# A change to a kernel

A Trainium2 kernel in raw Bass. Each change is traced through the code before it is run; then its result is given, and at the end why.

## The inputs

From the reference program:

~~~python
D_MODEL = 1024
BATCH = 1
SEQ = 256
DEPTH = 2
HEAD_DIM = 64
MLA_HEADS = 8
MLA_Q_RANK = 256
MLA_KV_RANK = 128
MLA_NOPE = 64
MLA_ROPE = 32
MLA_V = 64
DSA_HEADS = 4
IDX_HEADS = 8
IDX_DIM = 32
DSA_TOPK_MAX = 256
DIL_CONFIGS = ((128, 1), (512, 4), (2048, 16))
DIL_HEADS = 4
MIX_WIDTH = (MLA_HEADS + DSA_HEADS + DIL_HEADS) * HEAD_DIM
ROPE_THETA = 500000.0
ROT_HEAD_DIMS = HEAD_DIM // 4
ROT_IDX_DIMS = IDX_DIM // 4
Q_BLOCK = 128
N_GROUPS = 4
EXPERTS_PER_GROUP = 8
TOP_K_IN_GROUP = 2
EXPERT_HIDDEN = 256
DEEPNORM_ALPHA = (2.0 * DEPTH) ** 0.25
DEEPNORM_BETA = (8.0 * DEPTH) ** -0.25
LN_EPS = 1e-5
RMS_EPS = 1e-6
NEG_INF = -1e30
IN_SPLITS = (MLA_Q_RANK, MLA_KV_RANK, MLA_ROPE,
             DSA_HEADS * HEAD_DIM, HEAD_DIM, HEAD_DIM,
             IDX_HEADS * IDX_DIM, IDX_DIM, IDX_HEADS,
             3 * len(DIL_CONFIGS) * DIL_HEADS * HEAD_DIM)
IN_COLS = sum(IN_SPLITS)
GRID_W = 64
CTX_LEN = 256
N_MIXERS = 3
D_FF = 4 * D_MODEL
GLA_HEADS = 4
def setup_inputs(seed=0):
    out = dict(first_inputs(seed))
    for name, value in second_inputs(seed + 1).items():
        if name != "x":
            out[name + "_2"] = value
    return out
def setup_inputs(seed=0):
    import zlib
    import numpy as np
    out = dict(_drawn_inputs(seed))
    spreads = {}
    factors = {'mla_q_norm': 8.0,
     'mla_kv_norm': 8.0,
     'router_group_b': 8.0,
     'router_expert_b': 7.84,
     'gla_b_a2_2': 5.053,
     'gla_norm_2': 23.309,
     'ssd_conv_b_2': 8.0,
     'ssd_d_2': 8.0,
     'ssd_norm_2': 27.277}
    for name, (base, spread) in spreads.items():
        noise = np.random.default_rng([zlib.crc32(name.encode()), seed]).standard_normal(out[name].shape)
        drawn = base * np.exp(spread * noise) if base else spread * noise
        out[name] = __import__('jax').numpy.asarray(drawn.astype(out[name].dtype))
    for name, factor in factors.items():
        out[name] = (out[name] * factor).astype(out[name].dtype)
    return out
~~~

## The kernel

This version passes the check below. Parts that the changes do not touch are left out, as marked.

~~~python
import math
from contextlib import ExitStack
import numpy as np
import concourse.bass as bass
from concourse import mybir
F32 = mybir.dt.float32
F32R = mybir.dt.float32r
I32 = mybir.dt.int32
ALU = mybir.AluOpType
ACT = mybir.ActivationFunctionType
AX = mybir.AxisListType.X
P = 128
D = 1024
KT = D // P
# ... lines 15 to 18 left out
LN_EPS, RMS_EPS = 1e-5, 1e-6
# ... lines 20 to 27 left out
CHUNK = 512
# ... lines 29 to 72 left out
def bc(ap, axis, n):
    v = ap.unsqueeze(axis)
    shape = list(v.shape)
    shape[axis] = n
    return v.broadcast_to(shape)
# ... lines 78 to 85 left out
    def bank(self, key):
        return self.at[key][0]
    def claim(self, eng, key, l=0, step=0):
        b, i = self.at[key]
        eng.wait_ge(self.empty[b], l * self.uses[b] + (i + 1) + step)
    def filled(self, eng, key, l=0, step=0):
        b, i = self.at[key]
        eng.wait_ge(self.full[b], l * self.uses[b] + (i + 2) + step)
    def read(self, eng, key, l=0, step=0):
        b, i = self.at[key]
        eng.wait_ge(self.empty[b], l * self.uses[b] + (i + 2) + step)
    def fill_done(self, ins, key):
        ins.then_inc(self.full[self.at[key][0]], 1)
# ... lines 99 to 102 left out
    keys = [("xT", t, h) for t in range(TT) for h in range(2)]
# ... lines 104 to 142 left out
def block1(nc, io, c, X, dram_ada):
    with ExitStack() as ctx:
        place = [ctx]
        def sb(name, shape, dt=F32):
            return place[0].enter_context(nc.sbuf_tensor(name, shape, dt))
        def sem(name):
            return ctx.enter_context(nc.semaphore(name))
        ident, tab = c["ident"], c["tab"]
        bank = c["banks"]
# ... lines 152 to 156 left out
        MX = sb("MX", [P, 12, 4])
        SM = sb("SM", [P, 12, 4])
        ST = sb("ST", [P, 64])
# ... lines 160 to 234 left out
        sq_in, sq_out = sem("a_var"), sem("a_std")
# ... lines 236 to 642 left out
            def copy(l, key, dst, src, func=ACT.Copy):
                r.filled(act, key, l)
                r.read_done(nc.scalar.activation(dst, src, func), key)
# ... lines 646 to 765 left out
        def _(v):
# ... lines 767 to 785 left out
            def layer_norm(l, nth, ready):
                v.drain()
                for t in range(TT):
                    for j in range(2):
                        nc.vector.bn_stats(BN[:, t, j, :], X[:, t, j * 512:(j + 1) * 512])
                v.drain()
                for t in range(TT):
                    nc.vector.bn_aggr(MV[:, t, :], BN[:, t, :, :].rearrange("p a b -> p (a b)"))
                v.drain()
                nc.vector.tensor_scalar(ST[:, 8:10], MV[:, :, 1], LN_EPS, None, ALU.add).then_inc(sq_in, 1)
                v.wait_ge(ln_in, l * 64 + 32 * (nth - 1))
                v.nop(nofuse=True)
                for t in range(TT):
                    nc.vector.scalar_tensor_tensor(X[:, t, :], X[:, t, :], MV[:, t, 0:1], LN[:, 0, :], ALU.subtract, ALU.mult)
                v.wait_ge(sq_out, 3 * l + nth)
                v.nop(nofuse=True)
                nc.vector.reciprocal(ST[:, 12:14], ST[:, 10:12])
                v.drain()
                for t in range(TT):
                    nc.vector.scalar_tensor_tensor(X[:, t, :], X[:, t, :], ST[:, 12 + t:13 + t], LN[:, 1, :],
                                                   ALU.mult, ALU.add).then_inc(ready, 1)
# ... lines 807 to 911 left out
            with v.Fori(0, DEPTH, 1) as l:
# ... lines 913 to 919 left out
                nc.vector.tensor_scalar(ST[:, 0:4], ST[:, 0:4], RMS_EPS, None, ALU.add).then_inc(sq_in, 1)
                v.wait_ge(sq_out, 3 * l + 1)
# ... lines 922 to 970 left out
                for u in range(12):
# ... lines 972 to 979 left out
                    if u == 9:
# ... lines 981 to 984 left out
                        nc.vector.tensor_tensor(DW[:, 0], bc(DW[:, 2, :, 0, :], 2, 3),
                                                MX[:, 4:10, :].rearrange("p (g t) h -> p t g h", g=3), ALU.subtract).then_inc(dilm, 1)
# ... lines 987 to 1012 left out
                nc.vector.tensor_tensor(XL[:], X.rearrange("p t (n k) -> p t k n", k=KT), XH[:].bitcast(F32), ALU.subtract).then_inc(xl_done, 1)
# ... lines 1014 to 1022 left out
                nc.vector.tensor_tensor(RT[:, 1, :, 0:GROUPS], lg, bc(ST[:, 28:30], 2, GROUPS), ALU.subtract).then_inc(rexp_in, 1)
# ... lines 1024 to 1036 left out
                nc.vector.tensor_tensor(ST[:, 18:20], ST[:, 28:30], ST[:, 16:18], ALU.subtract).then_inc(rexp_in, 1)
# ... lines 1038 to 1083 left out
def setup(nc, io, c, X):
    ident, snake, ramp, tab = c["ident"], c["snake"], c["ramp"], c["tab"]
    with ExitStack() as ctx:
        def sb(name, shape, dt=F32):
            return ctx.enter_context(nc.sbuf_tensor(name, shape, dt))
# ... lines 1089 to 1144 left out
def constants(nc, ctx):
    def sb(name, shape):
        return ctx.enter_context(nc.sbuf_tensor(name, shape, F32))
# ... lines 1148 to 1151 left out
SLOTS = 2
NEGCLAMP = 43.0
GH, GK, GV, GR = 4, 128, 256, 16
GDK, GDV = 512, 1024
GLA_IN = 2 * GDK + 2 * GDV + 2 * GR
# ... lines 1157 to 1166 left out
        self.src, self.width, self.last = src, width, last
# ... lines 1168 to 1176 left out
def plan_block2(full, empty):
    r = Ring(full, empty)
    keys = []
    def turned(tag):
        return [("uT", tag, k) for k in range(KT)]
    def plan_ffn(i):
        nt = 4 if i == 0 else 2
        sums = 0
        for kind, b, *rest in mlp_steps():
            if kind == "f1":
                r.plan(("f1", i, 4 * b + rest[0]), rest[0] % (2 if nt == 4 else 4))
            elif rest[1] == 1 and (nt == 4 or b == NB - 1):
                for t in range(nt):
# ... lines 1190 to 1205 stand in the diff
    plan_ffn(0)
    keys = [("cw",)] + turned("m1")
    conv = []
    for m in range(NX + 2 * SG_ + 1):
        if m < NX + 2 * SG_:
            conv.append(("sc", m))
# ... lines 1212 to 1227 left out
    keys = [("yT", j) for j in range(8)] + [("sy", n, t) for n in range(2) for t in range(2)] + turned("f1")
# ... lines 1229 to 1232 left out
def plan_chunks(io):
    def cols(name, c0, c1, r0=0, lead=0):
        w = io[name][lead]
        return w[r0:r0 + D, c0:c1].rearrange("(k p) n -> p k n", p=P)
    out = {}
    def add(key, src, last):
        out[key] = Stage(src, src.shape[2], last)
    def ffn(i):
        nt = 4 if i == 0 else 2
        for q, (kind, b, *rest) in enumerate(mlp_steps()):
            if q % 4 == 0:
                split = 64 * i + q + 4
                if kind == "f1":
# ... lines 1246 to 1254 stand in the diff
    for n in range(2):
        add(("gy", n), cols("gla_w_out_2", n * CHUNK, (n + 1) * CHUNK), ("gy", n, 3))
    ffn(0)
    for n in range(8):
        add(("sc", n), cols("ssd_w_in_2", S_X + n * CHUNK, S_X + (n + 1) * CHUNK), ("sc", 4 * n + 3))
# ... lines 1260 to 1277 left out
def block2(nc, io, c, XA, dram_cum, dram_ada):
    with ExitStack() as ctx:
        def sb(name, shape, dt=F32):
            return ctx.enter_context(nc.sbuf_tensor(name, shape, dt))
        def sem(name):
            return ctx.enter_context(nc.semaphore(name))
        ident, snake, bank = c["ident"], c["snake"], c["banks"]
# ... lines 1285 to 1287 left out
        UT = sb("UT", [P, KT, 2 * SEQ])
        W = sb("W", [P, SLOTS, KT, CHUNK])
# ... lines 1290 to 1294 left out
        ST = sb("ST2", [P, 96])
        BN = sb("BN2", [P, 4, 2, 6])
        MV = sb("MV2", [P, 4, 2])
        ARENA = 26624
        with ExitStack() as mlp:
            def ml(name, shape, dt=F32R):
                return mlp.enter_context(nc.sbuf_tensor(name, shape, dt))
# ... lines 1302 to 1308 left out
        with ExitStack() as conv:
            for name, n in (("ahead_of_XHI", 14336), ("XHI", 4096), ("ahead_of_PHI", 5120), ("PHI", 3072)):
                part = conv.enter_context(nc.sbuf_tensor(name, [P, n], F32R))
# ... lines 1312 to 1314 left out
        A_ = sb("ARENA", [P, ARENA])
# ... lines 1316 to 1321 left out
        QD = carve(2048).rearrange("p (h n) -> p h n", h=GH)
        KD = carve(2048).rearrange("p (h n) -> p h n", h=GH)
        V = carve(4096).rearrange("p (t n) -> p t n", t=4)
        G = carve(4096).rearrange("p (t n) -> p t n", t=4)
        lg = carve(4096)
        LG = lg.rearrange("p (h z n) -> p h z n", h=GH, z=2)
        OT = lg.rearrange("p (h t n) -> p h t n", h=GH, t=4)
        HAT = carve(4096).rearrange("p (b z a n) -> p b z a n", b=2, z=2, a=2)
        KTOK = carve(2048).rearrange("p (b z c n) -> p b z c n", b=2, z=2, c=4)
        AM = carve(1024).rearrange("p (b n) -> p b n", b=2)
        S = carve(512).rearrange("p (z n) -> p z n", z=2)
        TRI = carve(256).rearrange("p (z n) -> p z n", z=2)
# ... lines 1334 to 1341 stand in the diff
        CDL = carve(2048).rearrange("p (g n) -> p g n", g=SG_)
        XTOK = carve(8192).rearrange("p (t n) -> p t n", t=4)
# ... lines 1344 to 1347 left out
        SEG = carve(4096).rearrange("p (j z h n) -> p j z h n", j=2, z=2, h=4)
# ... lines 1349 to 1356 left out
        CW = A_[:, o + 3088:o + 3280].rearrange("p (m k) -> p m k", k=6)
# ... lines 1358 to 1388 left out
        gn_in = sem("b_gate_weights")
# ... lines 1390 to 1392 left out
        sums_in = sem("b_sum_matrices")
        mb_in = sem("b_ada_gains")
# ... lines 1395 to 1401 stand in the diff
        st_rdy = sem("b_states")
        o_rdy = sem("b_gla_out")
# ... lines 1404 to 1438 left out
        def _(sp):
# ... lines 1440 to 1442 left out
            for n, key in enumerate(order):
# ... lines 1444 to 1451 left out
                for half in range(2):
                    if key[0] == "f2":
                        dst = rows_view(n % SLOTS)[:, 2 * half:2 * half + 2, :]
                        src = chunks[key].src[:, 2 * half:2 * half + 2, :]
                    else:
                        dst = W[:, n % SLOTS, 4 * half:4 * half + 4, 0:chunks[key].width]
                        src = chunks[key].src[:, 4 * half:4 * half + 4, :]
                    sp.dma_start(dst, src).then_inc(landed[n % SLOTS], 16)
        @block.gpsimd
        def _(pool):
# ... lines 1462 to 1473 left out
            def gains_load(i):
                if i:
                    pool.wait_ge(x_rdy, 2)
                for a in range(2):
                    for s in range(2 if i == 0 else 1):
# ... lines 1479 to 1485 stand in the diff
            for k in range(SCONV):
                pool.dma_start(CVR[k:k + 1, :], io["ssd_conv_w_2"][0, k:k + 1, :]).then_inc(conv_in, 16)
# ... lines 1488 to 1506 left out
        def _(pe):
            pe.wait_ge(start, 1)
            def weights(key):
                n = number[key]
                pe.wait_ge(landed[n % SLOTS], 32 * (n // SLOTS + 1))
                return W[:, n % SLOTS]
            def mm(key, cols, lhs, rhs, start=True, stop=True, rows=P):
                return nc.tensor.matmul(bank[r.bank(key)][0:rows, cols[0]:cols[1]], lhs, rhs, start=start, stop=stop)
            def turn(key, j, src):
# ... lines 1516 to 1525 stand in the diff
                        else:
                            last = turn(key, t, src(t, k))
                    r.fill_done(last, key)
            def x_tile(t, k):
                return XA[:, t, k * P:(k + 1) * P]
            def out_tile(t, k):
# ... lines 1532 to 1535 left out
            def across(key, w, m, n0, n1, rows=P):
                r.claim(pe, key)
                for k in range(KT):
                    last = mm(key, (0, n1 - n0), w[:, k, m[0]:m[1]], UT[:, k, n0:n1], k == 0, k == KT - 1, rows=m[1] - m[0])
                r.fill_done(last, key)
            def along(key, w, t, width):
                r.claim(pe, key)
                for k in range(KT):
                    last = mm(key, (0, width), UT[:, k, t * P:(t + 1) * P], w[:, k, 0:width], k == 0, k == KT - 1)
                r.fill_done(last, key)
            def ffn(i, nt, nth):
# ... lines 1547 to 1549 left out
                for q, (kind, b, *rest) in enumerate(STEPS_F):
# ... lines 1551 to 1565 left out
                    for t in range(nt):
# ... lines 1567 to 1576 left out
                        if last_block and kp == 1:
                            r.fill_done(last, key)
                    if not (last_block and kp == 1):
                        last.then_inc(sum_used, 1)
# ... lines 1581 to 1613 stand in the diff
                    key = ("kT", h, z)
                    r.claim(pe, key)
                    for ch in range(4):
                        last = turn(key, ch, HAT[:, h % 2, z, 1, ch * P:(ch + 1) * P])
                    r.fill_done(last, key)
                for z in range(2):
                    key = ("A", h, z)
                    r.claim(pe, key)
                    for ch in range(4):
                        sl = slice(ch * P, (ch + 1) * P)
# ... lines 1624 to 1633 stand in the diff
                for n in range(3):
                    key = ("kvs", h, n)
                    r.claim(pe, key)
                    for z in range(2):
# ... lines 1638 to 1646 stand in the diff
                    for j in range(2):
                        ch = 2 * s + j
                        cols = (j * GV, (j + 1) * GV)
# ... lines 1650 to 1661 stand in the diff
                for t in range(4):
                    along(("gy", n, t), w, t, CHUNK)
# ... lines 1664 to 1700 left out
            for s in range(2):
                for it in range(2):
                    for z in range(2):
                        terms = [jt for jt in range(2) if (jt <= it if z == 0 else jt >= it)]
# ... lines 1705 to 1780 left out
        def _(act):
            act.wait_ge(start, 1)
            def copy(key, dst, src, func=ACT.Copy, **kw):
                r.filled(act, key)
                r.read_done(nc.scalar.activation(dst, src, func, **kw), key)
            def turned(tag, nt, lay, kind):
                for k in range(KT):
                    key = ("uT", tag, k)
                    b = bank[r.bank(key)]
                    r.filled(act, key)
                    if kind is None:
                        last = nc.scalar.activation(UT[:, k, 0:nt * P], b[:, 0:nt * P], ACT.Copy)
                    else:
                        for s in range(nt // 2):
                            last = nc.scalar.activation(UT[:, k, s * SEQ:(s + 1) * SEQ], b[:, s * SEQ:(s + 1) * SEQ], ACT.Identity,
                                                        bias=acols[:, lay, kind, k, s:s + 1], scale=acols[:, lay, kind + 1, k, s:s + 1])
                    r.read_done(last, key)
            def turned_split(tag, nt, lay, kind, high):
                for k in range(KT):
# ... lines 1800 to 1802 left out
                    for dst in (UT, high):
                        for s in range(nt // 2):
                            last = nc.scalar.activation(dst[:, k, s * SEQ:(s + 1) * SEQ], b[:, s * SEQ:(s + 1) * SEQ], ACT.Identity,
                                                        bias=acols[:, lay, kind, k, s:s + 1], scale=acols[:, lay, kind + 1, k, s:s + 1])
                    r.read_done(last, key)
            def high_parts(i):
                for q, (kind, b, *rest) in enumerate(STEPS_F):
                    if q % 4 == 0:
                        n = number[(kind, i, b)]
                        act.wait_ge(landed[n % SLOTS], 32 * (n // SLOTS + 1))
# ... lines 1813 to 1836 stand in the diff
                nc.scalar.activation(hat[:, 0], hat[:, 0], ACT.Exp)
# ... lines 1838 to 1867 stand in the diff
            def conv_high(m):
                n = number[("sc", m // 4)]
# ... lines 1870 to 1873 left out
                nc.scalar.activation(PHI[:, m % 3], W[:, n % SLOTS, :, (m % 4) * P:(m % 4 + 1) * P], ACT.Copy).then_inc(conv_hi, 1)
            conv_high(0)
            conv_high(1)
            for m in range(NX + 2 * SG_ + 1):
                if m + 2 < NX + 2 * SG_:
                    conv_high(m + 2)
                if m >= 1:
# ... lines 1881 to 1885 left out
                    bias = CW[:, q, 5:6]
                    if q < NX:
                        nc.scalar.activation(XD[:, q % 2, :].rearrange("p (s n) -> p s n", s=2), acc, ACT.Silu, bias=bias).then_inc(xd_rdy, 1)
                    elif q < NX + SG_:
                        nc.scalar.activation(BDL[:, q - NX, :], acc[:, 0, :], ACT.Silu, bias=bias)
                        nc.scalar.activation(XD[:, q % 2, SEQ:2 * SEQ], acc[:, 1, :], ACT.Silu, bias=bias).then_inc(xd_rdy, 1)
                    else:
                        nc.scalar.activation(CDL[:, q - NX - SG_, :], acc[:, 0, :], ACT.Silu, bias=bias).then_inc(xd_rdy, 1)
# ... lines 1894 to 1911 left out
            nc.scalar.activation(DROW[:, 1, :], DROW[:, 1, :], ACT.Exp).then_inc(sp_out, 1)
# ... lines 1913 to 1916 left out
            nc.scalar.activation(EC[:], CUM[:, 0:2, :], ACT.Exp).then_inc(ec_out, 1)
# ... lines 1918 to 1922 left out
            for g in range(SG_):
# ... lines 1924 to 1927 left out
                for jt in range(2):
                    act.wait_ge(seg_rdy, 2 * g + jt + 1)
                    for z in range(2):
                        i0, i1 = (jt * P, SEQ) if z == 0 else (0, (jt + 1) * P)
                        for h in range(4):
                            col = z * SH + 4 * g + h
# ... lines 1934 to 1947 stand in the diff
            def residual(name, args, nt, a):
                v.wait_ge(mb_in, 64 if name == "gy" else 96)
                for n in range(2):
                    sl = slice(n * CHUNK, (n + 1) * CHUNK)
# ... lines 1952 to 1958 left out
            def layer_norm(nth, nsq, nt):
                v.drain()
                for t in range(nt):
                    for j in range(2):
                        nc.vector.bn_stats(BN[:, t, j, :], XA[:, t, j * 512:(j + 1) * 512])
                v.drain()
                for t in range(nt):
                    nc.vector.bn_aggr(MV[:, t, :], BN[:, t, :, :].rearrange("p a b -> p (a b)"))
                v.drain()
                nc.vector.tensor_scalar(ST[:, 0:nt], MV[:, 0:nt, 1], LN_EPS, None, ALU.add).then_inc(sq_in, 1)
                v.wait_ge(ln_in, 32 * nth)
                for t in range(nt):
                    nc.vector.scalar_tensor_tensor(XA[:, t, :], XA[:, t, :], MV[:, t, 0:1], LNP[:, 0, :], ALU.subtract, ALU.mult)
                v.wait_ge(sq_out, nsq)
                nc.vector.reciprocal(ST[:, 32:32 + nt], ST[:, 16:16 + nt])
                v.drain()
                for t in range(nt):
                    nc.vector.scalar_tensor_tensor(XA[:, t, :], XA[:, t, :], ST[:, 32 + t:33 + t], LNP[:, 1, :], ALU.mult, ALU.add)
                v.drain().then_inc(x_rdy, 1)
            def ffn(i, nt):
                for k in range(KT):
                    r.read(v, ("uT", f"f{i}", k))
                    nc.vector.tensor_tensor(UL[:, k, 0:nt * P], UT[:, k, 0:nt * P], UH[:, k, 0:nt * P].bitcast(F32),
                                            ALU.subtract).then_inc(ul_done, 1)
                def low_part(q):
                    v.wait_ge(hi_done, 64 * i + q + 1)
                    nc.vector.tensor_tensor(piece_view(WPL, q), piece_src(i, q), piece_view(WPH, q).bitcast(F32),
                                            ALU.subtract).then_inc(lo_done, 1)
# ... lines 1987 to 2001 left out
                def sums(b, n):
                    if nt == 2 and b < NB - 1:
                        return
                    sl = slice(n * CHUNK, (n + 1) * CHUNK)
# ... lines 2006 to 2014 left out
                for q, (kind, b, *rest) in enumerate(STEPS_F):
                    if q + 2 < len(STEPS_F):
                        low_part(q + 2)
                    if kind == "f1":
# ... lines 2019 to 2024 stand in the diff
            def gate_logits(h):
                for z in range(2):
                    key = ("gl", h, z)
# ... lines 2028 to 2048 stand in the diff
                    cu = cum.rearrange("p (c n) -> p c n", c=4)
                    f = ST[:, 40 + 24 * (h % 2) + 12 * z:52 + 24 * (h % 2) + 12 * z]
                    if z == 1:
                        nc.vector.tensor_tensor(L, L, cum, ALU.subtract)
# ... lines 2053 to 2060 left out
                    nc.vector.tensor_tensor(f[:, 8:12], f[:, 0:4], f[:, 4:8], ALU.subtract)
                    nc.vector.scalar_tensor_tensor(cu, cu, 1.0 / GATE_NORM, bc(f[:, 4:8], 2, P), ALU.mult, ALU.subtract)
                    v.drain()
                    nc.vector.tensor_scalar(hat[:, z, 0, :], cum, NEGCLAMP, None, ALU.min)
# ... lines 2065 to 2070 stand in the diff
                    nc.vector.tensor_tensor(hat[:, z, 1, :], hat[:, z, 1, :], KD[:, h, :], ALU.mult)
                v.drain().then_inc(hats, 1)
            def attn_mask(h):
                am = AM[:, h % 2].rearrange("p (c n) -> p c n", c=4)
                tmp = LG[:, h, 0, :].rearrange("p (c n) -> p c n", c=4)
                for z, dst in ((0, am), (1, tmp)):
                    key = ("A", h, z)
                    r.filled(v, key)
                    r.read_done(nc.vector.tensor_tensor(dst, bank[r.bank(key)][:, :].rearrange("p (c n) -> p c n", c=4),
                                                        bc(TRI[:, z, :], 1, 4), ALU.mult), key)
                v.drain()
                nc.vector.tensor_tensor(am, am, tmp, ALU.add).then_inc(am_rdy, 1)
            STEPS = ((2, 3), (3, 2), (0, 1))
            def states(h):
                for n in range(3):
                    key = ("kvs", h, n)
                    r.filled(v, key)
                    b = bank[r.bank(key)]
                    for z in range(2):
                        f = ST[:, 40 + 24 * (h % 2) + 12 * z:52 + 24 * (h % 2) + 12 * z]
                        ch = STEPS[n][z]
                        kv = b[:, z * GV:(z + 1) * GV]
                        if n == 0:
                            last = nc.vector.tensor_scalar(S[:, z, :], kv, f[:, 8 + ch:9 + ch], None, ALU.mult)
                        else:
                            nc.vector.tensor_scalar(S[:, z, :], S[:, z, :], f[:, ch:ch + 1], None, ALU.mult)
                            v.drain()
                            last = nc.vector.scalar_tensor_tensor(S[:, z, :], kv, f[:, 8 + ch:9 + ch], S[:, z, :], ALU.mult, ALU.add)
                    r.read_done(last, key)
                    v.drain()
# ... lines 2101 to 2147 stand in the diff
            r.read(v, ("cw",))
            for k in range(KT):
                r.read(v, ("uT", "m1", k))
                nc.vector.tensor_tensor(XLO[:, k], UT[:, k], XHI[:, k].bitcast(F32), ALU.subtract).then_inc(x_low, 1)
            def conv_low(m):
                w = (slice(None), number[("sc", m // 4)] % SLOTS, slice(None), slice((m % 4) * P, (m % 4 + 1) * P))
                v.wait_ge(conv_hi, m + 1)
                nc.vector.tensor_tensor(WLO[w], W[w], PHI[:, m % 3].bitcast(F32), ALU.subtract).then_inc(conv_lo, 1)
# ... lines 2156 to 2176 left out
            nc.vector.tensor_tensor(UT[:], XLO[:].bitcast(F32), XHI.bitcast(F32), ALU.add).then_inc(x_whole, 1)
# ... lines 2178 to 2188 left out
            nc.vector.tensor_tensor(DA[:], DT[:], bc(DROW[:, 1, :], 1, 4), ALU.mult).then_inc(da_rdy, 1)
# ... lines 2190 to 2267 left out
            for g in range(SG_):
                r.read(v, ("sz", g // 2, g % 2))
            Y = XTOK[:, 0:2, :]
            nc.vector.tensor_tensor(Y, Y, Z, ALU.mult)
            v.drain()
            for t in range(2):
# ... lines 2274 to 2280 stand in the diff
            for t in range(2):
# ... lines 2282 to 2290 stand in the diff
_SECOND = ["c_2", "ctx_2", "c_ctx_2", "ada_w_2", "ada_b_2", "ln_g_2", "ln_b_2", "ffn_w1_2", "ffn_w2_2",
           "gla_w_in_2", "gla_w_a2_2", "gla_b_a2_2", "gla_norm_2", "gla_w_out_2", "ssd_w_in_2", "ssd_conv_w_2",
           "ssd_conv_b_2", "ssd_dt_bias_2", "ssd_a_log_2", "ssd_d_2", "ssd_norm_2", "ssd_w_out_2"]
# ... lines 2294 to 2318 left out
    arrays, io = {}, {}
# ... lines 2320 to 2322 left out
        io[name] = nc.dram_tensor(f"in_{name}", a.shape, _mybir.dt.from_np(a.dtype), kind="ExternalInput").ap()
# ... lines 2324 to 2327 left out
~~~

## The check

Each version is built for the chip and then run in the instruction-level simulator with its race detector on. The run must end, and the outputs must be finite and agree with the reference within bounds. A version can fail by a data race, a semaphore race, a deadlock, NaN or inf, wrong values, a read of memory that it has not written, or a refusal by the build. The simulator fills memory that was never written with NaN and refuses most reads of bytes that still belong to an earlier tile.

## Change 1, to the kernel above

~~~diff
--- before.py
+++ after.py
@@ -1190,16 +1190,20 @@
                     r.plan(("f2", i, b, rest[0], t), 2 + sums % 6 if nt == 4 else 4 + sums)
                     sums += 1
     keys += turned("m0")
-    keys += [("gq", h) for h in range(GH)] + [("gk", h) for h in range(GH)] + [("ga", z) for z in range(2)]
-    keys += [("gl", h, z) for h in range(2) for z in range(2)] + [("gv", n, t) for n in range(2) for t in range(4)]
-    keys += [("gl", h, z) for h in range(2, 4) for z in range(2)] + [("gg", n, t) for n in range(2) for t in range(4)]
+    keys += [("ga",)] + [("gl", h, z) for h in range(GH) for z in range(2)]
+    keys += [("gq", h) for h in range(GH)] + [("gk", h) for h in range(GH)]
+    def along(what, n, ts):
+        return [(what, n, t) for t in ts]
     def head_pre(h):
         return [("kT", h, z) for z in range(2)] + [("A", h, z) for z in range(2)]
-    keys += head_pre(0)
-    for h in range(GH):
-        if h + 1 < GH:
-            keys += head_pre(h + 1)
-        keys += [("kvs", h, n) for n in range(3)] + [("go", h, s) for s in range(2)]
+    def head_states(h):
+        return [("kvs", h, n) for n in range(3)]
+    def head_out(h):
+        return [("go", h, s) for s in range(2)]
+    keys += along("gv", 0, range(4)) + head_pre(0) + along("gv", 1, range(4)) + head_states(0) + head_pre(1)
+    keys += along("gg", 0, range(2)) + head_out(0) + head_states(1) + along("gg", 0, range(2, 4)) + head_out(1)
+    keys += along("gg", 1, range(2)) + head_pre(2) + head_pre(3) + head_states(2) + head_states(3)
+    keys += along("gg", 1, range(2, 4)) + head_out(2) + head_out(3)
     keys += turned("o0") + [("gy", n, t) for n in range(2) for t in range(4)] + turned("f0")
     for n, k in enumerate(keys):
         r.plan(k, n % 8)
@@ -1246,9 +1250,9 @@
                     add(("f1", i, b), cols("ffn_w1_2", b * CHUNK, (b + 1) * CHUNK, lead=i), split)
                 else:
                     add(("f2", i, b), io["ffn_w2_2"][i, b * CHUNK:(b + 1) * CHUNK, :].rearrange("(k p) n -> p k n", p=P), split)
+    add("ga", cols("gla_w_in_2", 2 * GDK + 2 * GDV, GLA_IN), ("ga",))
     add("gq", cols("gla_w_in_2", 0, GDK), ("gq", 3))
     add("gk", cols("gla_w_in_2", GDK, 2 * GDK), ("gk", 3))
-    add("ga", cols("gla_w_in_2", 2 * GDK + 2 * GDV, GLA_IN), ("ga", 1))
     for what, c0 in (("gv", 2 * GDK), ("gg", 2 * GDK + GDV)):
         for n in range(2):
             add((what, n), cols("gla_w_in_2", c0 + n * CHUNK, c0 + (n + 1) * CHUNK), (what, n, 3))
@@ -1334,8 +1338,13 @@
         RST = carve(512)
         SRS = carve(1536).rearrange("p (s z n) -> p s z n", s=3, z=2)
         GGAIN = carve(256)
-        AT = A_[0:GR, 20480:21504].rearrange("p (z n) -> p z n", z=2)
-        WA2 = A_[0:GR, 21504:22528].rearrange("p (z n) -> p z n", z=2)
+        AT = A_[0:2 * GR, 20480:20992]
+        WA2 = A_[0:2 * GR, 20992:22016].rearrange("p (z n) -> p z n", z=2)
+        LSG = V.rearrange("p t n -> p (t n)").rearrange("p (h n) -> p h n", h=GH)
+        def entering(h, s):
+            if h % 2 == 0:
+                return SRS[:, s]
+            return (QD[:, 0], QD[:, 1], KD[:, 0])[s].rearrange("p (z n) -> p z n", z=2)
         TMPR = A_[:, 18432:19456].rearrange("p (b n) -> p b n", b=2)
         cur[0] = 0
         BDL = carve(2048).rearrange("p (g n) -> p g n", g=SG_)
@@ -1395,7 +1404,8 @@
         cols_rdy = sem("b_ada_cols")
         x_rdy = sem("b_x_ready")
         sq_in, sq_out = sem("b_var"), sem("b_std")
-        lsg_in, lsg_out = sem("b_gate_exponent"), sem("b_gate_log")
+        lsg_in, lsg_out, lsg_used = sem("b_gate_exponent"), sem("b_gate_log"), sem("b_gate_log_used")
+        w2_zero = sem("b_gate_weights_cleared")
         hx_in, hx_out = sem("b_decay_exponents"), sem("b_decays")
         hats = sem("b_hats")
         am_rdy = sem("b_attn_masked")
@@ -1479,7 +1489,9 @@
                         pool.dma_start(MB[:, a, s, :], dram_ada[i, s, (2 + 3 * a) * D:(3 + 3 * a) * D].partition_broadcast(P)).then_inc(mb_in, 16)
             ln_load(0, 0)
             gains_load(0)
-            pool.dma_start(WA2, io["gla_w_a2_2"][0].rearrange("z r n -> r z n")).then_inc(gn_in, 16)
+            pool.wait_ge(w2_zero, 1)
+            for z in range(2):
+                pool.dma_start(WA2[z * GR:(z + 1) * GR, z, :], io["gla_w_a2_2"][0, z]).then_inc(gn_in, 16)
             pool.dma_start(GGAIN, io["gla_norm_2"][0, :].partition_broadcast(P)).then_inc(gain_in, 16)
             ln_load(0, 1)
             r.read(pool, ("f2", 0, NB - 1, 1, 3))
@@ -1516,10 +1528,12 @@
                 m = src.shape[1]
                 k = src.shape[0]
                 return nc.tensor.transpose(bank[r.bank(key)][0:m, j * P:j * P + k], src, ident[0:k, 0:k])
-            def turned(tag, src, nt, snaked):
+            def turned(tag, src, nt, snaked, ready=None):
                 for k in range(KT):
                     key = ("uT", tag, k)
                     r.claim(pe, key)
+                    if ready is not None:
+                        ready(k)
                     for t in range(nt):
                         if snaked and t < 2:
                             last = mm(key, (t * P, (t + 1) * P), src(t, k), snake[:])
@@ -1581,33 +1595,27 @@
             pe.wait_ge(w2_in, 64)
             turned("m0", x_tile, 4, True)
             await_turned("m0")
-            w = weights("gq")
+            w = weights("ga")
+            key = ("ga",)
+            r.claim(pe, key)
+            for k in range(KT):
+                last = mm(key, (0, 512), w[:, k, 0:2 * GR], UT[:, k, :], k == 0, k == KT - 1, rows=2 * GR)
+            r.fill_done(last, key)
+            pe.wait_ge(gn_in, 32)
+            r.read(pe, ("ga",))
             for h in range(GH):
-                across(("gq", h), w, (h * P, (h + 1) * P), 0, 512)
-            w = weights("gk")
-            for h in range(GH):
-                across(("gk", h), w, (h * P, (h + 1) * P), 0, 512)
-            w = weights("ga")
-            for z in range(2):
-                across(("ga", z), w, (z * GR, (z + 1) * GR), 0, 512)
-            pe.wait_ge(gn_in, 16)
-            for z in range(2):
-                r.read(pe, ("ga", z))
-            def logits(h):
                 for z in range(2):
                     key = ("gl", h, z)
                     r.claim(pe, key)
-                    r.fill_done(mm(key, (0, 512), WA2[:, z, h * P:(h + 1) * P], AT[:, z, :]), key)
-            for what, h0 in (("gv", 0), ("gg", 2)):
-                logits(h0)
-                logits(h0 + 1)
-                for n in range(2):
-                    w = weights((what, n))
-                    for t in range(4):
-                        along((what, n, t), w, t, CHUNK)
-            for n in range(2):
-                for t in range(4):
-                    r.read(pe, ("gv", n, t))
+                    r.fill_done(mm(key, (0, 512), WA2[:, z, h * P:(h + 1) * P], AT), key)
+            for what in ("gq", "gk"):
+                w = weights(what)
+                for h in range(GH):
+                    across((what, h), w, (h * P, (h + 1) * P), 0, 512)
+            def part(what, n, ts):
+                w = weights((what, n))
+                for t in ts:
+                    along((what, n, t), w, t, CHUNK)
             def head_pre(h):
                 pe.wait_ge(hats, h + 1)
                 for z in range(2):
@@ -1624,10 +1632,7 @@
                         last = mm(key, (ch * P, (ch + 1) * P), HAT[:, h % 2, z, 1, sl], HAT[:, h % 2, z, 0, sl])
                     r.fill_done(last, key)
             STEPS = ((2, 3), (3, 2), (0, 1))
-            head_pre(0)
-            for h in range(GH):
-                if h + 1 < GH:
-                    head_pre(h + 1)
+            def head_states(h):
                 vcol = slice(h * GV, (h + 1) * GV)
                 for z in range(2):
                     r.read(pe, ("kT", h, z))
@@ -1638,9 +1643,11 @@
                         ch = STEPS[n][z]
                         last = mm(key, (z * GV, (z + 1) * GV), KTOK[:, h % 2, z, ch, :], V[:, ch, vcol])
                     r.fill_done(last, key)
+            enter = {(3, 0): 0, (0, 0): 1, (1, 0): 2, (2, 1): 0, (1, 1): 1, (0, 1): 2}
+            def head_out(h):
+                vcol = slice(h * GV, (h + 1) * GV)
                 pe.wait_ge(am_rdy, h + 1)
                 pe.wait_ge(st_rdy, h + 1)
-                enter = {(3, 0): 0, (0, 0): 1, (1, 0): 2, (2, 1): 0, (1, 1): 1, (0, 1): 2}
                 for s in range(2):
                     key = ("go", h, s)
                     r.claim(pe, key)
@@ -1650,12 +1657,35 @@
                         terms = [(AM[:, h % 2, ch * P:(ch + 1) * P], V[:, ch, vcol])]
                         for z in range(2):
                             if (ch, z) in enter:
-                                terms.append((HAT[:, h % 2, z, 0, ch * P:(ch + 1) * P], SRS[:, enter[(ch, z)], z, :]))
+                                terms.append((HAT[:, h % 2, z, 0, ch * P:(ch + 1) * P], entering(h, enter[(ch, z)])[:, z, :]))
                         for q, (a, b) in enumerate(terms):
                             last = mm(key, cols, a, b, q == 0, q == len(terms) - 1)
                     r.fill_done(last, key)
-            pe.wait_ge(o_rdy, 1)
-            turned("o0", out_tile, 4, True)
+            part("gv", 0, range(4))
+            for t in range(4):
+                r.read(pe, ("gl", t, 1))
+            head_pre(0)
+            part("gv", 1, range(4))
+            for t in range(4):
+                r.read(pe, ("gv", 0, t))
+            head_states(0)
+            head_pre(1)
+            part("gg", 0, range(2))
+            head_out(0)
+            head_states(1)
+            part("gg", 0, range(2, 4))
+            head_out(1)
+            part("gg", 1, range(2))
+            head_pre(2)
+            head_pre(3)
+            for t in range(4):
+                r.read(pe, ("gv", 1, t))
+            head_states(2)
+            head_states(3)
+            part("gg", 1, range(2, 4))
+            head_out(2)
+            head_out(3)
+            turned("o0", out_tile, 4, True, lambda k: pe.wait_ge(o_rdy, 1 if k < KT // 2 else 2))
             await_turned("o0")
             for n in range(2):
                 w = weights(("gy", n))
@@ -1813,24 +1843,18 @@
                     if q >= PIECES:
                         piece_used(act, i, q - PIECES)
                     nc.scalar.activation(piece_view(WPH, q), piece_src(i, q), ACT.Copy).then_inc(hi_done, 1)
-            def std(n, w):
+            def std(n, a, b):
                 act.wait_ge(sq_in, n)
-                nc.scalar.activation(ST[:, 16:16 + w], ST[:, 0:w], ACT.Sqrt).then_inc(sq_out, 1)
+                nc.scalar.activation(ST[:, 16 + a:16 + b], ST[:, a:b], ACT.Sqrt).then_inc(sq_out, 1)
             act.wait_ge(cols_rdy, 1)
             turned("m0", 4, 0, 0)
+            copy(("ga",), AT, bank[r.bank(("ga",))][0:2 * GR, :])
             for h in range(GH):
-                copy(("gq", h), QD[:, h, :], bank[r.bank(("gq", h))][:, :], scale=GK ** -0.5)
+                act.wait_ge(lsg_in, h + 1)
+                nc.scalar.activation(LSG[:, h, :], LSG[:, h, :], ACT.Exp)
+            act.drain()
             for h in range(GH):
-                copy(("gk", h), KD[:, h, :], bank[r.bank(("gk", h))][:, :])
-            for z in range(2):
-                copy(("ga", z), AT[:, z, :], bank[r.bank(("ga", z))][0:GR, :])
-            def log_sigmoid(h):
-                for z in range(2):
-                    act.wait_ge(lsg_in, 2 * h + z + 1)
-                    sl = HAT[:, h % 2, z, 0, :]
-                    nc.scalar.activation(sl, sl, ACT.Exp)
-                    act.drain()
-                    nc.scalar.activation(sl, sl, ACT.Ln, bias=1.0).then_inc(lsg_out, 1)
+                nc.scalar.activation(LSG[:, h, :], LSG[:, h, :], ACT.Ln, bias=1.0).then_inc(lsg_out, 1)
             def decays(h):
                 act.wait_ge(hx_in, h + 1)
                 hat = HAT[:, h % 2]
@@ -1838,30 +1862,44 @@
                 nc.scalar.activation(hat[:, 1], hat[:, 1], ACT.Exp)
                 f = ST[:, 40 + 24 * (h % 2):64 + 24 * (h % 2)]
                 nc.scalar.activation(f, f, ACT.Exp).then_inc(hx_out, 1)
-            for what, func, dst in (("gv", ACT.Copy, V), ("gg", ACT.Silu, G)):
-                for n in range(2):
-                    for t in range(4):
-                        key = (what, n, t)
-                        copy(key, dst[:, t, n * CHUNK:(n + 1) * CHUNK], bank[r.bank(key)][:, :], func)
             def key_turns(h):
                 for z in range(2):
                     key = ("kT", h, z)
                     if h >= 2 and z == 0:
                         r.filled(act, ("kvs", h - 2, 2))
                     copy(key, KTOK[:, h % 2, z], bank[r.bank(key)][:, :].rearrange("p (c n) -> p c n", c=4))
-            log_sigmoid(0)
+            def part(what, n, ts):
+                dst, func = (V, ACT.Copy) if what == "gv" else (G, ACT.Silu)
+                for t in ts:
+                    key = (what, n, t)
+                    copy(key, dst[:, t, n * CHUNK:(n + 1) * CHUNK], bank[r.bank(key)][:, :], func)
+            for h in range(GH):
+                copy(("gq", h), QD[:, h, :], bank[r.bank(("gq", h))][:, :], scale=GK ** -0.5)
             decays(0)
+            for h in range(2):
+                copy(("gk", h), KD[:, h, :], bank[r.bank(("gk", h))][:, :])
+            decays(1)
+            for h in range(2, GH):
+                copy(("gk", h), KD[:, h, :], bank[r.bank(("gk", h))][:, :])
+            act.wait_ge(lsg_used, 1)
+            part("gv", 0, range(4))
             key_turns(0)
-            for h in range(1, GH):
-                log_sigmoid(h)
-                decays(h)
-                key_turns(h)
-            std(1, 16)
+            part("gv", 1, range(4))
+            key_turns(1)
+            part("gg", 0, range(4))
+            decays(2)
+            part("gg", 1, range(2))
+            decays(3)
+            key_turns(2)
+            key_turns(3)
+            std(1, 0, 8)
+            part("gg", 1, range(2, 4))
+            std(2, 8, 16)
             turned("o0", 4, 0, None)
-            std(2, 4)
+            std(3, 0, 4)
             turned_split("f0", 4, 0, 2, UH)
             high_parts(0)
-            std(3, 4)
+            std(4, 0, 4)
             act.wait_ge(pads, 1)
             copy(("cw",), CW, bank[r.bank(("cw",))][:, 0:192].rearrange("p (m k) -> p m k", k=6))
             turned_split("m1", 4, 1, 0, XHI)
@@ -1934,14 +1972,14 @@
                             last = nc.scalar.activation(SEG[:, jt, z, h, :], SEG[:, jt, z, h, :], ACT.Exp,
                                                         bias=NCUM[:, jt, col:col + 1])
                     last.then_inc(seg_exp, 1)
-            std(4, 2)
+            std(5, 0, 2)
             for j in range(8):
                 key = ("yT", j)
                 copy(key, UT[:, j, :], bank[r.bank(key)][:, :])
-            std(5, 2)
+            std(6, 0, 2)
             turned_split("f1", 2, 1, 2, UH)
             high_parts(1)
-            std(6, 2)
+            std(7, 0, 2)
         @block.vector
         def _(v):
             v.wait_ge(start, 1)
@@ -2019,6 +2057,7 @@
                         hidden(b, rest[0])
                     elif rest[1] == 1:
                         sums(b, rest[0])
+            nc.vector.memset(WA2, 0.0).then_inc(w2_zero, 1)
             nc.vector.tensor_scalar(acols[:, :, 1::2], acols[:, :, 1::2], 1.0, None, ALU.add).then_inc(cols_rdy, 1)
             v.wait_ge(w2_in, 64)
             v.wait_ge(rows_in, 16)
@@ -2028,21 +2067,25 @@
                     r.filled(v, key)
                     r.read_done(nc.vector.tensor_scalar(LG[:, h, z, :], bank[r.bank(key)][:, :], GB2[:, z * GH + h:z * GH + h + 1],
                                                         None, ALU.add), key)
+            def gate_logs(h):
+                v.wait_ge(lsg_out, h + 1)
+                L = LG[:, h].rearrange("p z n -> p (z n)")
+                return nc.vector.scalar_tensor_tensor(L, L, 0.0, LSG[:, h, :], ALU.min, ALU.subtract)
             for h in range(GH):
                 gate_logits(h)
+                v.drain()
+                L = LG[:, h].rearrange("p z n -> p (z n)")
+                nc.vector.scalar_tensor_tensor(LSG[:, h, :], L, -1.0, L, ALU.mult, ALU.min).then_inc(lsg_in, 1)
+            for h in range(GH):
+                last = gate_logs(h)
+            last.then_inc(lsg_used, 1)
             v.drain()
-            def head_hats(h):
+            def head_cums(h):
                 hat = HAT[:, h % 2]
+                if h >= 2:
+                    r.filled(v, ("go", h - 2, 1))
                 for z in range(2):
                     L = LG[:, h, z, :]
-                    if h >= 2 and z == 0:
-                        r.filled(v, ("go", h - 2, 1))
-                    nc.vector.scalar_tensor_tensor(hat[:, z, 0, :], L, -1.0, L, ALU.mult, ALU.min).then_inc(lsg_in, 1)
-                for z in range(2):
-                    L = LG[:, h, z, :]
-                    v.wait_ge(lsg_out, 2 * h + z + 1)
-                    nc.vector.scalar_tensor_tensor(L, L, 0.0, hat[:, z, 0, :], ALU.min, ALU.subtract)
-                    v.drain()
                     cum = hat[:, z, 1, :]
                     nc.vector.tensor_tensor_scan(cum, RST, L, 0.0, ALU.mult, ALU.add)
                     v.drain()
@@ -2065,6 +2108,10 @@
                     v.drain()
                     last = nc.vector.tensor_scalar(cum, cum, -1.0, NEGCLAMP, ALU.mult, ALU.min)
                 v.drain().then_inc(hx_in, 1)
+            def head_hats(h):
+                hat = HAT[:, h % 2]
+                r.read(v, ("gq", h))
+                r.read(v, ("gk", h))
                 v.wait_ge(hx_out, h + 1)
                 for z in range(2):
                     nc.vector.tensor_tensor(hat[:, z, 0, :], hat[:, z, 0, :], QD[:, h, :], ALU.mult)
@@ -2101,47 +2148,74 @@
                     for z in range(2):
                         f = ST[:, 40 + 24 * (h % 2) + 12 * z:52 + 24 * (h % 2) + 12 * z]
                         nxt = (STEPS[n + 1] if n < 2 else (1, 0))[z]
-                        nc.vector.tensor_scalar(SRS[:, n, z, :], S[:, z, :], f[:, 4 + nxt:5 + nxt], None, ALU.mult)
+                        nc.vector.tensor_scalar(entering(h, n)[:, z, :], S[:, z, :], f[:, 4 + nxt:5 + nxt], None, ALU.mult)
                     v.drain()
                 v.drain().then_inc(st_rdy, 1)
-            head_hats(0)
-            attn_mask(0)
-            for h in range(GH):
-                if h + 1 < GH:
-                    head_hats(h + 1)
-                    attn_mask(h + 1)
-                states(h)
+            def head_taken(h):
                 for s in range(2):
                     key = ("go", h, s)
                     r.filled(v, key)
                     r.read_done(nc.vector.tensor_copy(OT[:, h, 2 * s:2 * s + 2, :],
                                                       bank[r.bank(key)][:, :].rearrange("p (j n) -> p j n", j=2)), key)
-            v.drain()
-            SQ = HAT.rearrange("p b z a (c n) -> p (b z a c) n", n=GV)
-            for t in range(4):
-                for h in range(GH):
-                    sl = OT[:, h, t, :]
-                    nc.vector.tensor_tensor_reduce(SQ[:, t * GH + h, :], sl, sl, 1.0 / GV, 0.0,
-                                                   ALU.mult, ALU.add, ST[:, t * GH + h:t * GH + h + 1])
+            def squares(h):
+                for t in range(4):
+                    if t % 2 == 0:
+                        v.drain()
+                    nc.vector.tensor_tensor_reduce(KD[:, 1, (t % 2) * GV:(t % 2 + 1) * GV], OT[:, h, t, :], OT[:, h, t, :], 1.0 / GV, 0.0,
+                                                   ALU.mult, ALU.add, ST[:, 4 * h + t:4 * h + t + 1])
+            def gains(n):
+                for t in range(4):
+                    r.read(v, ("gg", n, t))
+                for t in range(4):
+                    g = G[:, t, n * CHUNK:(n + 1) * CHUNK].rearrange("p (h n) -> p h n", h=2)
+                    nc.vector.tensor_tensor(g, g, bc(GGAIN, 1, 2), ALU.mult)
+            def variance(n):
+                v.drain()
+                nc.vector.tensor_scalar(ST[:, 8 * n:8 * n + 8], ST[:, 8 * n:8 * n + 8], RMS_EPS, None, ALU.add).then_inc(sq_in, 1)
+            def normed(n):
+                v.wait_ge(sq_out, n + 1)
+                nc.vector.reciprocal(ST[:, 16 + 8 * n:24 + 8 * n], ST[:, 16 + 8 * n:24 + 8 * n])
+                v.drain()
+                for h in (2 * n, 2 * n + 1):
+                    for t in range(4):
+                        nc.vector.scalar_tensor_tensor(OT[:, h, t, :], OT[:, h, t, :], ST[:, 16 + 4 * h + t:17 + 4 * h + t],
+                                                       G[:, t, h * GV:(h + 1) * GV], ALU.mult, ALU.mult)
+                v.drain().then_inc(o_rdy, 1)
+            head_cums(0)
+            head_cums(1)
+            head_hats(0)
+            head_hats(1)
+            attn_mask(0)
+            states(0)
+            attn_mask(1)
+            head_taken(0)
+            states(1)
+            head_cums(2)
+            squares(0)
+            head_hats(2)
+            head_taken(1)
+            head_cums(3)
+            squares(1)
+            variance(0)
+            head_hats(3)
+            attn_mask(2)
+            states(2)
+            attn_mask(3)
+            states(3)
             v.wait_ge(gain_in, 16)
-            v.drain()
-            for t in range(4):
-                nc.vector.tensor_tensor(G[:, t].rearrange("p (h n) -> p h n", h=GH), G[:, t].rearrange("p (h n) -> p h n", h=GH),
-                                        bc(GGAIN, 1, GH), ALU.mult)
-            nc.vector.tensor_scalar(ST[:, 0:16], ST[:, 0:16], RMS_EPS, None, ALU.add).then_inc(sq_in, 1)
-            v.wait_ge(sq_out, 1)
-            nc.vector.reciprocal(ST[:, 16:32], ST[:, 16:32])
-            v.drain()
-            for t in range(4):
-                for h in range(GH):
-                    sl = slice(h * GV, (h + 1) * GV)
-                    nc.vector.scalar_tensor_tensor(OT[:, h, t, :], OT[:, h, t, :], ST[:, 16 + t * GH + h:17 + t * GH + h], G[:, t, sl],
-                                                   ALU.mult, ALU.mult)
-            v.drain().then_inc(o_rdy, 1)
+            gains(0)
+            normed(0)
+            head_taken(2)
+            gains(1)
+            head_taken(3)
+            squares(2)
+            squares(3)
+            variance(1)
+            normed(1)
             residual("gy", (), 4, 0)
-            layer_norm(1, 2, 4)
+            layer_norm(1, 3, 4)
             ffn(0, 4)
-            layer_norm(2, 3, 4)
+            layer_norm(2, 4, 4)
             for b in range(2):
                 nc.vector.memset(PRE[:, b], 0.0)
             v.drain().then_inc(pads, 1)
@@ -2274,7 +2348,7 @@
                 nc.vector.tensor_tensor_reduce(Z[:, t, :], XTOK[:, t, :], XTOK[:, t, :], 1.0 / SDI, 0.0, ALU.mult, ALU.add, ST[:, t:t + 1])
             v.drain()
             nc.vector.tensor_scalar(ST[:, 0:2], ST[:, 0:2], RMS_EPS, None, ALU.add).then_inc(sq_in, 1)
-            v.wait_ge(sq_out, 4)
+            v.wait_ge(sq_out, 5)
             nc.vector.reciprocal(ST[:, 16:18], ST[:, 16:18])
             v.drain()
             v.wait_ge(ng_in, 16)
@@ -2282,9 +2356,9 @@
                 nc.vector.scalar_tensor_tensor(XTOK[:, t, :], XTOK[:, t, :], ST[:, 16 + t:17 + t], NG, ALU.mult, ALU.mult)
             v.drain().then_inc(y_rdy, 1)
             residual("sy", (), 2, 0)
-            layer_norm(3, 5, 2)
+            layer_norm(3, 6, 2)
             ffn(1, 2)
-            layer_norm(4, 6, 2)
+            layer_norm(4, 7, 2)
 _FIRST = ["x", "positions", "w_in", "mla_q_norm", "mla_kv_norm", "mla_w_uq", "mla_w_ukv", "w_o", "ln1_g", "ln1_b",
           "router_group_w", "router_group_b", "router_expert_w", "router_expert_b", "expert_w_gate",
           "expert_w_up", "expert_w_down", "ln2_g", "ln2_b"]
~~~

### Trace

1. Hunks in order.
 - `plan_block2`: `("ga", z)` becomes one `("ga",)`. `gl` moves ahead of `gq`/`gk`, and `gv`/`gg` are spread between the head steps.
 - `plan_chunks`: chunk `ga` comes first, with last key `("ga",)`.
 - Arena: `AT` is [32, 512] at 20480, `WA2` is [32, 2, 512] at 20992. `LSG` lies on `V`. `entering` puts odd heads on `QD[:, 0]`, `QD[:, 1]`, `KD[:, 0]`.
 - Semaphores: `lsg_used` and `w2_zero` are new.
 - Pool: two `WA2` DMAs wait for `w2_zero`.
 - PE: `turned` gets `ready`; the GLA section is reordered; `o_rdy` is waited at 1, then 2.
 - ACT: `std(n, a, b)`, a batched Exp/Ln on `LSG`, and a new copy order.
 - DVE: memset of `WA2`, `gate_logs`, `head_cums` split from `head_hats`, `squares`/`gains`/`variance`/`normed` per half, and `sq_out` counts raised by one.

2. Ring order. With `m0` at 0..7, `ga` is n=8, bank 0. `gl` takes banks 1..7,0; `gq` 1-4; `gk` 5,6,7,0; `gv0` 1-4; `kT0` 5,6; `A0` 7,0; `gv1` 1-4; `kvs0` 5,6,7; `kT1` 0,1; `A1` 2,3; `gg0` t0,1 4,5; `go0` 6,7; `kvs1` 0,1,2; `gg0` t2,3 3,4; `go1` 5,6; `gg1` t0,1 7,0; `kT2` 1,2; `A2` 3,4; `kT3` 5,6; `A3` 7,0; `kvs2` 1,2,3; `kvs3` 4,5,6; `gg1` t2,3 7,0; `go2` 1,2; `go3` 3,4; `o0` from 5. The PE calls from `part("gv", 0, range(4))` to `head_out(3)` follow exactly this list, so each bank's counts rise in plan order.

3. Weights. Chunk numbers are `ga` 0, `gq` 1, `gk` 2, `gv` 3 and 4, `gg` 5 and 6. PE uses them in that order. `part("gg", 1, ...)` is called twice and asks the same `landed` value twice, which is harmless. The loader's own wait is left out; its last keys remain the last uses of each chunk.

4. Are the gate operands whole? `nc.vector.memset(WA2, 0.0).then_inc(w2_zero, 1)` comes before any DVE wait except `start` in the printed code. Pool then writes rows 0-15 of z=0 and rows 16-31 of z=1, and PE waits `gn_in` 32, both DMAs. `AT` rows 0-31 come from `bank[...][0:2 * GR, :]`, and PE does `r.read(pe, ("ga",))`. The product over 32 rows adds exact zeros for the other direction. Both operands are [32, n] from partition 0, legal for PE.

5. Arena sums: QD 0, KD 2048, V 4096, G 8192, lg 12288, HAT 16384, KTOK 20480, AM 22528, S 23552, TRI 24064, RST 24320, SRS 24832, GGAIN 26368, end 26624 = `ARENA`. `AT`/`WA2` end at 22016, inside `KTOK`. `key_turns(0)` writes there only after `kT0` fills, behind all `gl` matmuls. The Trainium skill's TensorE page says matmuls start and complete in program order, which closes this overlap.

6. Does `LSG` collide with `V`? DVE writes `LSG[h]`, `lsg_in` 1..4; ACT runs four Exps, drains, then four Lns, `lsg_out` 1..4. `gate_logs(h)` waits h+1, and the last one raises `lsg_used`. ACT does `act.wait_ge(lsg_used, 1)` before `part("gv", 0, ...)`. DVE is strict FIFO, so the last read stands for all four. DVE drains before `head_cums(0)` scans `L`. The formula is unchanged: min(L,0) - ln(1+exp(-|L|)).

7. `QD`/`KD` readiness: removing the old drain of work between copies and hats leaves `head_hats(h)` with `r.read(v, ("gq", h))` and the same for `gk`. ACT copies `gk` 0,1 before `decays(1)`; `decays(0)` needs `hx_in` 1 from `head_cums(0)`, which needs no PE result beyond `gl`. No cycle here.

8. Odd-head states. `states(1)` writes `QD[:, 0]`, `QD[:, 1]`, `KD[:, 0]`; their last readers, `head_hats(0)` and `head_hats(1)`, stand earlier on DVE and end in drains. `states(3)` rewrites them after `head_taken(1)` saw both `go1` fills. `SRS` is rewritten by `states(2)` after `head_taken(0)`. `squares` scratches `KD[:, 1]`, dead after `head_hats(1)`; it drains at t=0 and t=2, so the two 256-column halves never overlap unfinished writes.

9. Double-buffered tiles. `head_cums(2)` overwrites `HAT[:, 0]` after `filled ("go", 0, 1)`, and `f` at ST 40:64 after `states(0)`. `head_cums(3)` uses ST 64:88 after `states(1)`. `attn_mask(2)` rewrites `AM[0]` after `go0`, `attn_mask(3)` `AM[1]` after `go1`. `KTOK[0]` is guarded by `r.filled(act, ("kvs", h - 2, 2))`. `OT[:, h]` lies on `LG[:, h]`, whose last use is `attn_mask(h)`, always ahead of `head_taken(h)`.

10. Is there a deadlock in the middle? PE `head_pre(2)` needs `hats` 3; DVE needs `hx_out` 3; ACT `decays(2)` follows all four `gg0` copies; PE filled those before `head_pre(2)`. `gg0` t2 claims bank 3, freed by `attn_mask(1)`, before any such wait. For h=3, ACT first copies `gg1` t0,1 (bank 7 from `go0`, bank 0 from `kvs1`), both already free. `kT3` needs banks 5,6, freed by `head_taken(1)`, before `head_hats(3)`. The circle does not form.

11. Tail. ACT `std(1, 0, 8)` stands before the `gg1` t2,3 copies and needs only `variance(0)`. PE's `gg1` t2,3 need `attn_mask(3)`, which precedes `gains(0)` and `normed(0)`. `gains(1)` then reads all `gg1`, and `std(2, 8, 16)` waits `variance(1)` after `go3`. `normed(1)` waits `sq_out` 2. Does any scalar column mix? `squares` writes 4h+t and `normed` reads 16+4h+t: 16..23 for n=0, 24..31 for n=1, matching std's slices. `gains` is followed by a drain before its products are read: in `normed(0)` after the reciprocal, and in `squares` for n=1.

12. Later counts: layer norms wait 3, 4, 6, 7 and the SSD norm 5; ACT's stds are 3, 4, 5, 6, 7 in the same order. `o_rdy` 1 covers heads 0,1, needed for k 0..3 if `out_tile` uses head k//2; that body is left out, but `GV` = 256 is two 128-column tiles per head, which fits. ACT writes `UT` for `o0` only after its fill, behind every `along` of `gv` and `gg` on PE.

13. Forecast: no fault followed from any step. The riskiest new access is `LSG` on `V`, closed by `act.wait_ge(lsg_used, 1)`; next is `entering` for odd heads, closed by DVE order and `head_taken(1)`. Remaining doubt lies in the left-out lines of the loader and `out_tile`. The version should pass.

Verdict before the run: it passes the check (chance of passing: 85 in 100).

### Result

The version passed the check. It also gave the right result on a Trainium2 chip.

## Why change 1 passed

A near version failed with a data race:

~~~text
RaceCondition: Single-core race (core 0)
WRITE(ARENA) without proper synchronization with prior op WRITE(ARENA) which is DVE instruction #844, but this WRITE is only synchronized with DVE instructions through #843.
Prior Instruction I-12741 : DVE TENSOR_TENSOR_REDUCE out=[dt.float32@ARENA_set+2560:[[26624, 128], [1, 256]], dt.float32@ST2_set:[[96, 128], [1, 1]]] in=[dt.float32@ARENA_set+12288:[[26624, 128], [1, 256]], dt.float32@ARENA_set+12288:[[26624, 128], [1, 256]], 0, 0.00390625] isa_opcode=174 verify=True op_name=TENSOR_TENSOR_REDUCE rd1_en=True subdim=0 shape=CustomDveShape.TTSS imm2=0.0 row=1 perf_max=0 stateful=False 
[cut]
~~~

From that version to this one:

~~~diff
--- before.py
+++ after.py
@@ -2159,6 +2159,7 @@
                                                       bank[r.bank(key)][:, :].rearrange("p (j n) -> p j n", j=2)), key)
             def squares(h):
-                v.drain()
                 for t in range(4):
+                    if t % 2 == 0:
+                        v.drain()
                     nc.vector.tensor_tensor_reduce(KD[:, 1, (t % 2) * GV:(t % 2 + 1) * GV], OT[:, h, t, :], OT[:, h, t, :], 1.0 / GV, 0.0,
                                                    ALU.mult, ALU.add, ST[:, 4 * h + t:4 * h + t + 1])
~~~

The tightest new place is the scratch of `squares(h)`. It writes four reduce results of 256 columns into only two slots, `KD[:, 1, (t % 2) * GV:(t % 2 + 1) * GV]`, so t=2 rewrites the slot of t=0 and t=3 that of t=1. In this version `if t % 2 == 0:` puts a `v.drain()` before t=0 and t=2, so every rewrite has a drain between it and the earlier write.

The near version drains once, before the loop. The message names a prior `TENSOR_TENSOR_REDUCE` with output at ARENA+2560 and inputs at +12288. `KD` starts at 2048 and one head is 512, so 2560 is `KD[:, 1]`, first half; 12288 is `OT[:, 0, 0]`. That is `squares(0)`, t=0, DVE #844. The later write is cut from the message; likely it is t=2, synchronized only through #843.

The deciding rule comes from the message: a DVE write over an earlier DVE write needs a drain or wait between them, and queue order alone does not count. The Trainium skill's VectorE page warns of same-engine read-after-write only and does not name this pair. No printed line reads the scratch, only the `ST` sums, so wrong values from that race are unlikely; the near version on a chip is not run.

The other new overlays hold too: `lsg_used` guards `V`, and `states(1)` rewrites `QD[:, 0]`, `QD[:, 1]` and `KD[:, 0]` through `entering` only after `head_hats(1)`.

The trace in hindsight. The forecast was right. Step 8 decided it: "it drains at t=0 and t=2" includes the drain before t=2, which the near version lacked. Recounting the ring banks (`ga` n=8 through `o0` from bank 5), the arena sum to 26624, the seven `sq_out` counts and the `ST` columns finds agreement. Step 13 ranked `LSG` on `V` as the riskiest access, while the near run failed in the scratch that step 8 had closed. Step 3 rested on the left-out loader wait and step 12 on the left-out body of `out_tile`; the pass settles both for the simulator, and the right result on the chip agrees.

To carry over. When a change shrinks a discarded-output scratch to fewer slots than there are writes in the loop, count which iterations share a slot and check for a drain between each such pair on the same Vector queue, even if nothing reads the scratch.
